# Second-half out-projection: raw first-half blocks rebuilt from resident SBUF splits, the first up-projection weight sums moved, and the filler rates retuned

A Trainium2 kernel in Tile, reviewed for correctness before it was run.

## The reference

~~~python
import jax, jax.numpy as jnp
from jax import lax
import numpy as np
D_MODEL = 1024
BATCH = 1
SEQ = 1024
DEPTH = 1
SB_HEADS = 8
SB_HEAD_DIM = 64
MLA_HEADS = 8
QK_NOPE_DIM = 64
QK_ROPE_DIM = 32
V_HEAD_DIM = 64
Q_LORA_RANK = 256
KV_LORA_RANK = 128
SB_WIDTH = SB_HEADS * SB_HEAD_DIM
MLA_WIDTH = MLA_HEADS * V_HEAD_DIM
D_MIX = SB_WIDTH + MLA_WIDTH
IN_COLS = 3 * SB_WIDTH + Q_LORA_RANK + KV_LORA_RANK + QK_ROPE_DIM
D_FF = 2816
CONV_WIDTH = 3
PLE_DIM = 256
Q_BLOCK = 128
ROPE_THETA = 10000.0
NORM_EPS = 1e-6
MAX_POS_OFFSET = 4096
kernel_name = 'hybrid_stickbreak_mla_block'
def rms_norm(x, gain):
    xf = x.astype(jnp.float32)
    y = xf * lax.rsqrt(jnp.mean(xf * xf, axis=-1, keepdims=True) + NORM_EPS)
    return (y * gain.astype(jnp.float32)).astype(x.dtype)
def rope_tables(positions, dtype):
    inv_freq = 1.0 / (ROPE_THETA ** (jnp.arange(0, QK_ROPE_DIM, 2, dtype=jnp.float32) / QK_ROPE_DIM))
    ang = positions.astype(jnp.float32)[..., None] * inv_freq
    return jnp.cos(ang).astype(dtype), jnp.sin(ang).astype(dtype)
def apply_rope(x, cos, sin):
    x1, x2 = jnp.split(x, 2, axis=-1)
    return jnp.concatenate([x1 * cos - x2 * sin, x2 * cos + x1 * sin], axis=-1)
def stick_breaking_attention(q, k, v):
    seq = q.shape[1]
    scale = SB_HEAD_DIM ** -0.5
    outs = []
    for start in range(0, seq, Q_BLOCK):
        end = start + Q_BLOCK
        z = jnp.einsum('bqhd,bkhd->bhqk', q[:, start:end], k[:, :end]).astype(jnp.float32) * scale
        t_idx = start + jnp.arange(Q_BLOCK)[:, None]
        s_idx = jnp.arange(end)[None, :]
        strict = s_idx < t_idx
        log_keep = jnp.where(strict, -jax.nn.softplus(z), 0.0)
        log_keep_after = lax.cumsum(log_keep, axis=3, reverse=True) - log_keep
        weights = jnp.where(strict, jnp.exp(jax.nn.log_sigmoid(z) + log_keep_after), 0.0)
        outs.append(jnp.einsum('bhqk,bkhd->bqhd', weights.astype(v.dtype), v[:, :end]))
    return jnp.concatenate(outs, axis=1)
def mla_attention(q_nope, q_rope, k_nope, k_rope, v):
    seq = q_nope.shape[1]
    scale = (QK_NOPE_DIM + QK_ROPE_DIM) ** -0.5
    outs = []
    for start in range(0, seq, Q_BLOCK):
        end = start + Q_BLOCK
        s = (jnp.einsum('bqhd,bkhd->bhqk', q_nope[:, start:end], k_nope[:, :end])
             + jnp.einsum('bqhd,bkd->bhqk', q_rope[:, start:end], k_rope[:, :end]))
        s = s.astype(jnp.float32) * scale
        causal = jnp.arange(end)[None, :] <= (start + jnp.arange(Q_BLOCK)[:, None])
        probs = jax.nn.softmax(jnp.where(causal, s, -jnp.inf), axis=-1)
        outs.append(jnp.einsum('bhqk,bkhd->bqhd', probs.astype(v.dtype), v[:, :end]))
    return jnp.concatenate(outs, axis=1)
def causal_depthwise_conv(u, w, b):
    c = u.shape[-1]
    y = lax.conv_general_dilated(u, w[:, None, :].astype(u.dtype), window_strides=(1,),
                                 padding=[(CONV_WIDTH - 1, 0)],
                                 dimension_numbers=('NWC', 'WIO', 'NWC'),
                                 feature_group_count=c)
    return y + b.astype(u.dtype)
def setup_inputs(seed: int = 0) -> dict:
    key = jax.random.key(seed)
    ks = jax.random.split(key, 24)
    f32 = jnp.float32
    def normal(k, shape, scale):
        return jax.random.normal(k, shape, f32) * scale
    def gain(k, shape):
        return 1.0 + 0.05 * jax.random.normal(k, shape, f32)
    L = DEPTH
    x = normal(ks[0], (BATCH, SEQ, D_MODEL), 1.0)
    p = normal(ks[1], (DEPTH, BATCH, SEQ, PLE_DIM), 1.0)
    offsets = jax.random.randint(ks[2], (BATCH, 1), 0, MAX_POS_OFFSET, dtype=jnp.int32)
    positions = offsets + jnp.arange(SEQ, dtype=jnp.int32)[None, :]
    return {
        'x': x,
        'p': p,
        'positions': positions,
        'w_in': normal(ks[3], (L, D_MODEL, IN_COLS), D_MODEL ** -0.5),
        'g_pre_mix': gain(ks[4], (L, D_MODEL)),
        'g_q_lat': gain(ks[5], (L, Q_LORA_RANK)),
        'w_q_up': normal(ks[6], (L, Q_LORA_RANK, MLA_HEADS * (QK_NOPE_DIM + QK_ROPE_DIM)), Q_LORA_RANK ** -0.5),
        'g_kv_lat': gain(ks[7], (L, KV_LORA_RANK)),
        'w_kv_up': normal(ks[8], (L, KV_LORA_RANK, MLA_HEADS * (QK_NOPE_DIM + V_HEAD_DIM)), KV_LORA_RANK ** -0.5),
        'g_grp_sb': gain(ks[9], (L, SB_WIDTH)),
        'g_grp_mla': gain(ks[10], (L, MLA_WIDTH)),
        'w_o': normal(ks[11], (L, D_MIX, D_MODEL), D_MIX ** -0.5),
        'g_post_mix': gain(ks[12], (L, D_MODEL)),
        'g_pre_ffn': gain(ks[13], (L, D_MODEL)),
        'w_up': normal(ks[14], (L, D_MODEL, 2 * D_FF), D_MODEL ** -0.5),
        'conv_w': normal(ks[15], (L, CONV_WIDTH, 2 * D_FF), CONV_WIDTH ** -0.5),
        'conv_b': normal(ks[16], (L, 2 * D_FF), 0.01),
        'w_down': normal(ks[17], (L, D_FF, D_MODEL), D_FF ** -0.5),
        'g_post_ffn': gain(ks[18], (L, D_MODEL)),
        'w_ple': normal(ks[19], (L, PLE_DIM, D_MODEL), PLE_DIM ** -0.5),
        'g_ple_gate': gain(ks[20], (L, D_MODEL)),
        'w_ple_gate': normal(ks[21], (L, D_MODEL, D_MODEL), D_MODEL ** -0.5),
        'b_ple_gate': normal(ks[22], (L, D_MODEL), 0.01),
        'g_post_ple': gain(ks[23], (L, D_MODEL)),
    }
def reference(x, p, positions, w_in, g_pre_mix, g_q_lat, w_q_up, g_kv_lat, w_kv_up,
              g_grp_sb, g_grp_mla, w_o, g_post_mix, g_pre_ffn, w_up, conv_w, conv_b,
              w_down, g_post_ffn, w_ple, g_ple_gate, w_ple_gate, b_ple_gate, g_post_ple):
    b, s, _ = x.shape
    cos, sin = rope_tables(positions, x.dtype)
    split_at = [SB_WIDTH, 2 * SB_WIDTH, 3 * SB_WIDTH,
                3 * SB_WIDTH + Q_LORA_RANK, 3 * SB_WIDTH + Q_LORA_RANK + KV_LORA_RANK]
    for i in range(DEPTH):
        h = rms_norm(x, g_pre_mix[i])
        proj = h @ w_in[i]
        sb_q, sb_k, sb_v, q_lat, kv_lat, k_rope = jnp.split(proj, split_at, axis=-1)
        o_sb = stick_breaking_attention(sb_q.reshape(b, s, SB_HEADS, SB_HEAD_DIM),
                                        sb_k.reshape(b, s, SB_HEADS, SB_HEAD_DIM),
                                        sb_v.reshape(b, s, SB_HEADS, SB_HEAD_DIM)).reshape(b, s, SB_WIDTH)
        q = (rms_norm(q_lat, g_q_lat[i]) @ w_q_up[i]).reshape(b, s, MLA_HEADS, QK_NOPE_DIM + QK_ROPE_DIM)
        q_nope, q_rope = jnp.split(q, [QK_NOPE_DIM], axis=-1)
        q_rope = apply_rope(q_rope, cos[:, :, None, :], sin[:, :, None, :])
        kv = (rms_norm(kv_lat, g_kv_lat[i]) @ w_kv_up[i]).reshape(b, s, MLA_HEADS, QK_NOPE_DIM + V_HEAD_DIM)
        k_nope, v_mla = jnp.split(kv, [QK_NOPE_DIM], axis=-1)
        k_rope = apply_rope(k_rope, cos, sin)
        o_mla = mla_attention(q_nope, q_rope, k_nope, k_rope, v_mla).reshape(b, s, MLA_WIDTH)
        mix = jnp.concatenate([rms_norm(o_sb, g_grp_sb[i]), rms_norm(o_mla, g_grp_mla[i])], axis=-1) @ w_o[i]
        x = x + rms_norm(mix, g_post_mix[i])
        h = rms_norm(x, g_pre_ffn[i])
        u = causal_depthwise_conv(h @ w_up[i], conv_w[i], conv_b[i])
        gate, val = jnp.split(u, 2, axis=-1)
        f = (jax.nn.gelu(gate, approximate=True) * val) @ w_down[i]
        x = x + rms_norm(f, g_post_ffn[i])
        e = p[i] @ w_ple[i]
        g = jax.nn.sigmoid(rms_norm(x, g_ple_gate[i]) @ w_ple_gate[i] + b_ple_gate[i])
        x = x + rms_norm(g * e, g_post_ple[i])
    return x
_drawn_inputs = setup_inputs
def setup_inputs(seed=0):
    import zlib
    import numpy as np
    out = dict(_drawn_inputs(seed))
    spreads = {}
    factors = {'conv_b': 7.687, 'g_ple_gate': 6.068, 'b_ple_gate': 64.0}
    for name, (base, spread) in spreads.items():
        noise = np.random.default_rng([zlib.crc32(name.encode()), seed]).standard_normal(out[name].shape)
        drawn = base * np.exp(spread * noise) if base else spread * noise
        out[name] = __import__('jax').numpy.asarray(drawn.astype(out[name].dtype))
    for name, factor in factors.items():
        out[name] = (out[name] * factor).astype(out[name].dtype)
    return out
~~~

## The kernel before

This version passed the check below.

Parts that the change does not touch are left out, as marked.

~~~python
import math
from contextlib import ExitStack
import concourse.bass as bass
import concourse.tile as tile
from concourse import mybir
from concourse.masks import make_identity
from concourse._compat import with_exitstack
F32 = mybir.dt.float32
F32R = mybir.dt.float32r
I32 = mybir.dt.int32
AF = mybir.ActivationFunctionType
ALU = mybir.AluOpType
AX = mybir.AxisListType
BF16 = mybir.dt.bfloat16
PSUM = bass.MemoryType.PSUM
P = 128
S = 1024
D = 1024
NT = 8
NK = 8
H = 512
HD = 64
DFF = 2816
NCH = DFF // P
EPS = 1e-6
NEG = -1.0e30
QL = 256
KVL = 128
ROPE = 32
LAT = QL + KVL + ROPE
QW = 96
MLA_SCALE = 96.0 ** -0.5
SB_RATE = 0.75
ML_RATE = (1.2, 0.8)
WO_RATE = (0.6, 0.6, 2.5)
AHEAD = 0.9
EMB_RATE = 1.0
LATER = (500, 0, 0, 2000)
NORM_GROUPS = (((0, 1), (2, 3)), ((0, 1, 2, 3),))
NORM_ACT = ((1, 3), ())
@with_exitstack
def tile_hybrid_block(ctx: ExitStack, tc: tile.TileContext, a: dict, out: bass.AP):
    nc = tc.nc
    act, dve, pool, pe, sp = nc.scalar, nc.vector, nc.gpsimd, nc.tensor, nc.sync
    const = ctx.enter_context(tc.tile_pool(name="const", bufs=1))
    stage = ctx.enter_context(tc.tile_pool(name="stage", bufs=1))
    dram = ctx.enter_context(tc.tile_pool(name="dram", bufs=1, space=bass.MemoryType.DRAM))
    o_dram = dram.tile([8, P, S], F32, name="o_dram")
    x1_dram = dram.tile([NT, P, D], F32, name="x1_dram")
    e_dram = dram.tile([NT, P, D], F32, name="e_dram")
    lat_dram = dram.tile([P, NT, LAT], F32, name="lat_dram")
    q_dram = dram.tile([4, P, NT, 2 * QW], F32, name="q_dram")
    k_dram = dram.tile([4, P, S], F32, name="k_dram")
    kr_dram = dram.tile([ROPE, S], F32, name="kr_dram")
    v_dram = dram.tile([P, NT, H], F32, name="v_dram")
    n0_dram = [dram.tile([2, P, H], F32, name=f"n0_dram{j}") for j in range(4)]
    p1_dram, u_dram = ([dram.tile([P, H], F32, name=f"{x}_dram{c}") for c in range(NCH)]
                       for x in ("p1", "u"))
    f_dram = [dram.tile([P, S], F32, name=f"f_dram{c}") for c in range(NCH)]
    ident = const.tile([P, P], F32, name="ident")
    make_identity(nc, ident)
    ident_r = const.tile([P, P], F32R, name="ident_r")
    ones_r = const.tile([P, 2], F32R, name="ones_r")
    mask_sb = const.tile([P, P], F32R, name="mask_sb")
    mask_ml = const.tile([P, P], F32R, name="mask_ml")
    one_f = const.tile([P, 2], F32, name="one_f")
# ... lines 67 to 69 left out
    def load_const(name, shape, dt=F32):
        t = const.tile(shape, dt, name="c_" + name)
# ... lines 72 to 77 left out
    def split(h, l, src, gain=None, on_pool=False):
        if gain is None:
            act.copy(h, src)
            (pool if on_pool else dve).tensor_tensor(l, src, h, ALU.subtract)
        else:
            act.activation(h, src, AF.Copy, scale=gain)
            dve.scalar_tensor_tensor(l, src, gain, h, ALU.mult, ALU.subtract)
    def load_w(src, width=512):
        w = stage.tile([P, 512], F32, tag="ws", name=nm("ws"), bufs=3)
        dst = w[:, :width]
        if len(src.shape) == 3:
            dst = dst.rearrange("p (a b) -> p a b", a=src.shape[1])
        sp.dma_start(dst, src)
        return w
    def split_w(src, width=512, gain=None, on_pool=False, where=None):
        w = load_w(src, width)
        wh = (where or stage).tile([P, 512], F32R, tag="wh", name=nm("wh"), bufs=4)
        wl = (where or stage).tile([P, 512], F32R, tag="wl", name=nm("wl"), bufs=4)
        split(wh[:, :width], wl[:, :width], w[:, :width], gain, on_pool)
        return wh, wl
    def mm3(ps, lh, ll, rh, rl, start, stop):
        pe.matmul(ps, lh, rh, start=start, stop=False)
        pe.matmul(ps, lh, rl, start=False, stop=False)
        pe.matmul(ps, ll, rh, start=False, stop=stop)
    def rstd_dve(small, ssq, count, n, tag, bufs=None):
        m = small.tile([P, n], F32, tag=tag + "m", name=nm(tag), bufs=bufs)
        y = small.tile([P, n], I32, tag=tag + "r", name=nm(tag), bufs=bufs)
        t = small.tile([P, n], F32, tag=tag + "t", name=nm(tag), bufs=bufs)
# ... lines 106 to 117 left out
    def rotate(eng, p_, x1, x2, cs, sn, shape):
        t = [p_.tile([P] + shape, F32, tag=f"rt{i}", name=nm("rt")) for i in range(2)]
# ... lines 120 to 125 left out
    cos_t = const.tile([P, NT, 16], F32, name="cos_t")
    sin_t = const.tile([P, NT, 16], F32, name="sin_t")
    class Fill:
# ... lines 129 to 134 left out
        def one(self):
# ... lines 136 to 145 left out
            tc.cur_priority -= later
        def step(self, amount=1.0):
            self.credit = self.credit + amount if self.gens else 0.0
            while self.credit >= 1.0 and self.gens:
# ... lines 150 to 162 left out
    def bank():
        return now["bank"]()
    def tmp(dt=F32):
        return now["tmp"](dt)
    big_a = ctx.enter_context(tc.tile_pool(name="big_a", bufs=2, reuse_waits="tile"))
    sb_scope = ExitStack()
    scope_b = ExitStack()
    big_b = scope_b.enter_context(tc.tile_pool(name="big_b", bufs=2, reuse_waits="tile"))
    ata = sb_scope.enter_context(tc.tile_pool(name="attn_a", bufs=1, side="right",
                                              reuse_waits="tile"))
    hTh = [p_.tile([P, 4, S], F32R, tag="b", name=nm("hTh")) for p_ in (big_a, big_b)]
    hTl = [p_.tile([P, 4, S], F32R, tag="b", name=nm("hTl")) for p_ in (big_a, big_b)]
    def sb_tiles(c):
        ks = [ata.tile([P, S], F32R, tag=tag, name=nm(tag), bufs=2) for tag in ("ka", "kb")]
        vt = [ata.tile([P, NT, P], F32R, tag="v", name=nm("v"), bufs=3) for _ in range(2)]
        return {"c": c, "k": ks, "v": vt}
    def w_in_block(ci, k4):
        return a["w_in"][ci, :, k4 * 4:k4 * 4 + 4, :]
    def project(ci, consume, ths=(0, 1), ws=None):
# ... lines 182 to 214 left out
    def to_v(tiles):
        def consume(th, ps):
            vr = ata.tile([P, H], F32, tag="vt", name=nm("vt"), bufs=2)
# ... lines 218 to 228 left out
    with tc.tile_pool(name="pre", bufs=1) as pre, \
            tc.tile_pool(name="prep", bufs=8, space=PSUM, reuse_waits="tile") as prep:
        def pbank(tag, bufs):
            return prep.tile([P, H], F32, tag=tag, name=nm("pm"), bufs=bufs)
        now["bank"] = lambda: pbank("mm", 5)
        xs = []
        def load_x(ts):
            for t in ts:
                xt = pre.tile([P, D], F32, tag="xt", name=nm("xt"), bufs=6)
# ... lines 238 to 243 left out
        posi = pre.tile([P, NT], I32, name="posi")
        pool.dma_start(posi, a["positions"])
        invf = pre.tile([P, 16], F32, name="invf")
# ... lines 247 to 252 left out
        for op_, dst in ((ALU.is_gt, mask_sb), (ALU.is_ge, mask_ml)):
            mf = pre.tile([P, P], F32, name=nm("mf"))
# ... lines 255 to 258 left out
        def normed(th):
            for ts in NORM_GROUPS[th]:
                n = len(ts)
                ssq = pre.tile([P, n], F32, tag=f"ssq{n}", name=nm("ssq"), bufs=2)
                for i, t in enumerate(ts):
                    junk = pre.tile([P, D], BF16, tag="junk", name=nm("junk"), bufs=1)
# ... lines 265 to 280 left out
        def split_of(w):
            wh = stage.tile([P, 512], F32R, tag="wh", name=nm("wh"), bufs=4)
            wl = stage.tile([P, 512], F32R, tag="wl", name=nm("wl"), bufs=4)
            split(wh, wl, w, None, True)
            return wh, wl
        posf = pre.tile([P, NT], F32, name="posf")
        ang = pre.tile([P, NT, 16], F32, name="ang")
        MAGIC = 12582912.0
# ... lines 289 to 297 left out
        def rotary():
# ... lines 299 to 301 left out
            for dst, off in ((sin_t, 0.0), (cos_t, 0.25)):
                kk = pre.tile([P, NT, 16], F32, tag="kk", name=nm("kk"), bufs=1)
                rr = pre.tile([P, NT, 16], F32, tag="rr", name=nm("rr"), bufs=1)
# ... lines 305 to 308 left out
                for c in parts:
                    pr = pre.tile([P, NT, 16], F32, tag="pr", name=nm("pr"), bufs=1)
# ... lines 311 to 317 left out
        wlh = pre.tile([P, NK, LAT], F32R, name="wlh")
        wll = pre.tile([P, NK, LAT], F32R, name="wll")
        lat = pre.tile([P, NT, LAT], F32, name="lat")
        def latents(th):
            ts = slice(th * 4, th * 4 + 4)
            lss = pre.tile([P, 4, 2], F32, tag="lss", name=nm("lss"), bufs=2)
            for j in range(4):
# ... lines 325 to 331 left out
                j2 = pre.tile([P, QL], BF16, tag="j2", name=nm("j2"), bufs=1)
# ... lines 333 to 368 left out
    atb = sb_scope.enter_context(tc.tile_pool(name="attn_b", bufs=1, side="right",
                                              reuse_waits="tile"))
    def tile4(tag, bufs):
        return atb.tile([P, S], F32R, tag=tag, name=nm(tag), bufs=bufs)
# ... lines 373 to 376 left out
    def weighted_sum(u, p_, ptr, pav, rate):
        g, w, v = u["g"], u["w"], u["v"]
        av = pav.tile([P, H], F32, tag="av", name=nm("av"))
# ... lines 380 to 387 left out
        for j in range(last + 1):
            lo = max(0, j - 4 * g) * P
            tr = nxt
            th = p_.tile([P, H], F32R, tag="th", name=nm("th"), bufs=2)
            tl = p_.tile([P, H], F32R, tag="tl", name=nm("tl"), bufs=2)
# ... lines 393 to 400 left out
        t_ = p_.tile([HD, H], F32, tag="tl", name=nm("tmp"), bufs=2)
# ... lines 402 to 431 left out
    def psum(name, bufs, side="left"):
        cm = tc.tile_pool(name=name, bufs=bufs, space=PSUM, side=side, reuse_waits="tile")
        return cm, cm.__enter__()
    def one_bank(pool_, tag):
        return pool_.tile([P, H], F32, tag=tag, name=nm(tag))
# ... lines 437 to 442 left out
    ptr = ctx.enter_context(tc.tile_pool(name="ptr", bufs=2, space=PSUM, reuse_waits="tile"))
    pav = ctx.enter_context(tc.tile_pool(name="pav", bufs=1, space=PSUM, reuse_waits="tile"))
    ppj = ctx.enter_context(tc.tile_pool(name="ppj", bufs=1, space=PSUM, reuse_waits="tile"))
# ... lines 446 to 448 left out
    now["tmp"] = lambda dt: atb.tile([P, H], dt, tag="lt", name=nm("lt"), bufs=4)
# ... lines 450 to 456 left out
    def mla_prepare(kv_only):
        if kv_only:
# ... lines 459 to 465 left out
            zs = big_a.tile([P, 4, H], F32R, tag="b", name="lkv")
# ... lines 467 to 503 left out
        for th in range(2):
            ls = lq[th]
            for t in range(4):
                qt = atb.tile([P, 8, QW], F32, tag="qt", name=nm("qt"), bufs=2)
# ... lines 508 to 523 left out
    high_q = [[atb.tile([P, H], F32R, name=f"qz{e}{i}") for i in range(3)] for e in range(2)]
# ... lines 525 to 531 left out
    for i in range(2):
        kc = atb.tile([P, S + 1], F32, tag="kc", name=f"kc{i}", bufs=2)
# ... lines 534 to 536 left out
    def sb_softmax(u):
# ... lines 538 to 540 left out
        for i in range(4 * g, 4 * g + 4):
# ... lines 542 to 546 left out
            for c0, c1 in pieces(n):
                sc = one_bank(py, "sc")[:, :c1 - c0]
                pe.matmul(sc, qz[:, zs], k[:, c0:c1], start=True, stop=False)
                pe.matmul(sc, q[:, qs], k[:, c0:c1], start=False, stop=c1 < n)
                if c1 == n:
# ... lines 552 to 557 left out
            dve.tensor_tensor(w[i], w[i], kc[:, S - n + 1:S + 1], ALU.mult)
            fill.step(SB_RATE)
            yield
    units = []
    def sb_pre(u):
        c, g, e = u["c"], u["g"], u["e"]
        if e == 0 and g == 0:
            fill.drain()
            sb_pre.o = atb.tile([P, S], F32, tag="o", name=nm("o"), bufs=1)
            if c < 3:
                z = sb_tiles(c + 1)
                pairs.append(z)
                for ci, f_ in ((c + 5, to_k), (c + 9, to_v), (c + 1, to_q)):
                    fill.add(project(ci, f_(z)), LATER[0])
            else:
                fill.add(mla_prepare(True), LATER[0])
        u["tiles"] = pairs[c]
        u["v"] = lambda j: pairs[c]["v"][e][:, j, :]
        u["out"] = sb_pre.o
        u["o"] = sb_pre.o[hs[e], g * H:(g + 1) * H]
        u["w"] = {i: atb.tile([P, (i + 1) * P], F32, tag=f"w{i}", name=nm(f"w{i}"))
                  for i in range(4 * g, 4 * g + 4)}
    for c in range(4):
        for e in range(2):
            for g in range(2):
                units.append({"c": c, "e": e, "g": g, "pre": sb_pre})
        units[-1]["post"] = lambda u: pool.dma_start(o_dram[u["c"]], u["out"])
    run_units(units, sb_softmax, atb, ptr, pav, (SB_RATE, SB_RATE))
    fill.drain()
    scope_b.close()
    x_cm.__exit__(None, None, None)
    mq_cm = tc.tile_pool(name="mla_q", bufs=1, reuse_waits="tile")
    mq = mq_cm.__enter__()
    x_cm, px = psum("px2", 1)
    now["bank"] = lambda: one_bank(ppj, "pj")
    sb_scope.close()
    shared = tc.tile_pool(name="shared", bufs=1, side="right", reuse_waits="tile")
    sh = shared.__enter__()
    def gain_row(name):
        t = sh.tile([P, D], F32, tag="gb", name=nm(name), bufs=2)
        sp.dma_start(t, a[name].to_broadcast([P, D]))
        return t
    def halves(p_):
        return [p_.tile([P, NK, H], F32R, tag="b", name=nm("bh")) for _ in range(2)]
    def group_ssq(src, sq, s, ps):
        act.activation(sq, src, AF.Square)
        dve.tensor_reduce(s[0], sq.rearrange("p c t -> p t c"), AX.X, ALU.add)
        split(s[1], s[2], s[0])
        pe.matmul(ps[:, :2], s[1], ones_r, start=True, stop=False)
        pe.matmul(ps[:, :2], s[2], ones_r, start=False, stop=True)
    def o_tile(c0, t):
        src = tmp().rearrange("p (c t) -> p c t", c=4)
        sp.dma_start(src, o_dram[c0:c0 + 4, :, t * P:(t + 1) * P].rearrange("c p t -> p c t"))
        return src
    def group_rstd(c0, ts):
        n = len(ts)
        ssm = sh.tile([P, n], F32, tag=f"ssm{n}", name=nm("ssm"))
        for j, t in enumerate(ts):
            src = o_tile(c0, t)
            sq = tmp().rearrange("p (c t) -> p c t", c=4)
            s_ = [sh.tile([P, P], dt, tag=f"s{i}", name=nm("s"))
                  for i, dt in enumerate((F32, F32R, F32R))]
            ps = bank()
            group_ssq(src, sq, s_, ps)
            dve.tensor_copy(ssm[:, j:j + 1], ps[:, 0:1])
            yield True
        return rstd_dve(sh, ssm, 512, n, f"rg{n}")
    def group_product(c0, ts, consume):
        for dh in range(2):
            ds_ = slice(dh * 512, dh * 512 + 512)
            wo = [split_w(a["w_o"][(c0 + c) * P:(c0 + c + 1) * P, ds_], 512,
                          g_grp[:, c0 + c:c0 + c + 1], where=now.get("wo")) for c in range(4)]
            yield True
            for j, t in enumerate(ts):
                src = o_tile(c0, t)
                oh = tmp(F32R).rearrange("p (c t) -> p c t", c=4)
                ol = tmp(F32R).rearrange("p (c t) -> p c t", c=4)
                act.copy(oh, src)
                pool.tensor_tensor(ol, src, oh, ALU.subtract)
                yield True
                ps = bank()
                for c in range(4):
                    pe.matmul(ps, oh[:, c], wo[c][0], start=c == 0, stop=False)
                    pe.matmul(ps, oh[:, c], wo[c][1], start=False, stop=False)
                yield
                for c in range(4):
                    pe.matmul(ps, ol[:, c], wo[c][0], start=False, stop=c == 3)
                consume(j, t, ds_, dh, ps)
                yield True
    def out_proj_sb(th, rows):
        ts = range(th * 4, th * 4 + 4)
        rsb = yield from group_rstd(0, ts)
        def consume(j, t, ds_, dh, ps):
            act.activation(rows[j][:, ds_], ps, AF.Copy, scale=rsb[:, j:j + 1])
        yield from group_product(0, ts, consume)
    def out_proj_mla(th, rows, h2):
        ts = range(th * 4, th * 4 + 4)
        rm = yield from group_rstd(4, ts)
        def consume(j, t, ds_, dh, ps):
            r = rows[j][:, ds_]
            dve.scalar_tensor_tensor(r, ps, rm[:, j:j + 1], r, ALU.mult, ALU.add)
        yield from group_product(4, ts, consume)
        hd_ = (slice(0, H), slice(H, D))
        def rstd_rows():
            ssq = sh.tile([P, 4], F32, tag="ssq", name=nm("ssq"), bufs=2)
            for j in range(4):
                junk = tmp().bitcast(BF16)
                act.activation(junk, rows[j], AF.Square, accum_out=ssq[:, j:j + 1])
            return rstd_dve(sh, ssq, D, 4, "rn", 2)
        r = rstd_rows()
        for j, t in enumerate(ts):
            dve.scalar_tensor_tensor(rows[j], rows[j], r[:, j:j + 1], g_post_mix, ALU.mult,
                                     ALU.mult)
            for h_ in hd_:
                xt = tmp()
                sp.dma_start(xt, a["x"][t * P:(t + 1) * P, h_])
                pool.tensor_tensor(rows[j][:, h_], rows[j][:, h_], xt, ALU.add)
            pool.dma_start(x1_dram[t], rows[j])
            yield "chain"
        r = rstd_rows()
        for j in range(4):
            for k4, h_ in enumerate(hd_):
                n = tmp()
                dve.scalar_tensor_tensor(n, rows[j][:, h_], r[:, j:j + 1], g_pre_ffn[:, h_],
                                         ALU.mult, ALU.mult)
                ps = bank() if th == 0 else one_bank(ptr, "tr")
                for k in range(4):
                    pe.transpose(ps[:, k * P:(k + 1) * P], n[:, k * P:(k + 1) * P], ident)
                if th == 0:
                    raw = tmp()
                    act.copy(raw, ps)
                    pool.dma_start(n0_dram[j][k4], raw)
                    d = [z[:, k4 * 4:k4 * 4 + 4, j * P:(j + 1) * P] for z in h2]
                    split(d[0], d[1], ps.rearrange("p (k t) -> p k t", k=4))
                    yield "chain"
                elif k4 == 0:
                    ps0 = ps
                else:
                    yield from combined(j, ps0, ps, h2)
    def combined(j, b12, b22, ts_):
        def out(i, src, on_pool=False):
            d = [z[:, :, j * P:(j + 1) * P] for z in ts_[i]]
            split(d[0], d[1], src.rearrange("p (k t) -> p k t", k=4), None, on_pool)
        def raw(k4):
            t = tmp()
            sp.dma_start(t, n0_dram[j][k4])
            return t
        b11 = raw(0)
        t1 = tmp()
        dve.tensor_tensor(t1, b12, b11, ALU.subtract)
        s22 = tmp()
        act.copy(s22, b22)
        t2 = tmp()
        pool.tensor_tensor(t2, s22, t1, ALU.subtract)
        t3 = tmp()
        dve.tensor_tensor(t3, s22, b12, ALU.subtract)
        out("t1", t1, True)
        yield "chain"
        out("t3", t3)
        b21 = raw(1)
        t4 = tmp()
        pool.tensor_tensor(t4, b21, t2, ALU.subtract)
        out("t2", t2)
        out("b22", b22)
        yield "chain"
        out("t4", t4, True)
        yield "chain"
    def embed(th, z):
        wple = [[split_w(a["w_ple"][k * P:(k + 1) * P, i * 512:(i + 1) * 512])
                 for k in range(2)] for i in range(2)]
        pt = []
        for i in range(2):
            t0 = th * H + i * 256
            pt.append(tmp().rearrange("p (t d) -> p t d", t=2))
            sp.dma_start(pt[i], a["p"][t0:t0 + 256, :].rearrange("(t p) d -> p t d", p=P))
        for j in range(2):
            ps = bank()
# ... lines 735 to 737 left out
            split(z[2 * j], z[2 * j + 1], ps)
        yield True
        for t in range(4):
            tk = slice(t * P, t * P + P)
            for i in range(2):
                ps = bank()
                for k in range(2):
                    mm3(ps, z[2 * k][:, tk], z[2 * k + 1][:, tk], wple[i][k][0],
                        wple[i][k][1], k == 0, k == 1)
                es = tmp()
                act.copy(es, ps)
                pool.dma_start(e_dram[th * 4 + t, :, i * 512:(i + 1) * 512], es)
                yield True
    def embed_early():
        z = big_a.tile([P, 4, H], F32R, tag="b", name="pe")
        yield from embed(0, [z[:, i] for i in range(4)])
    def embed_late():
        yield from embed(1, [sh.tile([P, H], F32R, tag=x, name=nm("pe"), bufs=b)
                             for x, b in (("uf", 3),) * 3 + (("t2", 6),)])
    def by_turns(a_, b_, rate):
        credit = 0.0
        for r in a_:
            credit += rate if r == "chain" else 0.0
            yield r
            while credit >= 1.0:
                credit -= 1.0
                yield next(b_, True)
        yield from b_
    def up_block(v, c, k4):
        return a["w_up"][v * NCH + c, :, k4 * 4:k4 * 4 + 4, :]
    def up_product(ps, w, b, start):
        for k in range(4):
# ... lines 770 to 775 left out
        for k in range(4):
            ks = slice(k * P, k * P + P)
            pe.matmul(ps, w[1][:, ks], b[0][:, k], start=False, stop=k == 3,
                      skip_group_check=not start)
    def up_sums(raw, s):
        a21, a22, a11 = (raw(1, 0), raw(1, 1), raw(0, 0))
        pool.tensor_tensor(s[0], a21, a22, ALU.add)
        pool.tensor_tensor(s[1], s[0], a11, ALU.subtract)
        pool.tensor_tensor(s[2], a11, a21, ALU.subtract)
        return (s[1], False), (s[0], False), (s[2], True), (a22, True)
    def up_sum_4(raw, s1, dst):
        pool.tensor_tensor(dst, raw(0, 1), s1, ALU.subtract)
        return ((dst, True),)
    def first_up_sums():
        s = [now["wo"].tile([P, 512], F32, tag="wh", name=nm("s"), bufs=4) for _ in range(3)]
        raw = lambda v, k4: load_w(up_block(v, 0, k4))
        some = up_sums(raw, s)
        def splits(slots):
            last = sh.tile([P, H], F32, tag="uf", name=nm("uf"), bufs=3)
            res = []
            for src, on_pool in some + up_sum_4(raw, s[1], last):
                w = [stage.tile([P, 512], F32R, tag=x, name=nm(x), bufs=4)
                     for x in ("wh", "wl")] if len(res) < 4 else [z[:, 0] for z in slots]
                split(w[0], w[1], src, None, on_pool)
                res.append(w)
            return res
        return splits
    def up_first(h2):
        todo = [(c, k4) for c in range(NCH) for k4 in range(2)]
        ready = []
        for c in range(NCH):
            ps = now["up"]()
            for k4 in range(2):
                while len(ready) < 3 and todo:
                    ready.append(split_w(up_block(0, todo[0][0], todo.pop(0)[1])))
                b = [z[:, k4 * 4:k4 * 4 + 4] for z in h2]
                yield from up_product(ps, ready.pop(0), b, k4 == 0)
                t = sh.tile([P, H], F32, tag="uf", name=nm("uf"), bufs=3)
                act.copy(t, ps)
                pool.dma_start((p1_dram, u_dram)[k4][c], t)
                yield True if k4 else None
            if c == NCH - 4:
                now["splits"] = first_up_sums()
    with tc.tile_pool(name="mla", bufs=1, side="right", reuse_waits="tile") as ml:
        now["up"] = bank
        now["tmp"] = lambda dt: sh.tile([P, H], dt, tag="t2", name=nm("t2"), bufs=6)
        kts = [[(mq if i < 2 else ml).tile([P, S], F32R, name=nm("kt")) for _ in range(2)]
               for i in range(3)]
        turn = {}
        def mt(tag, shape, dt, bufs):
# ... lines 826 to 828 left out
            return p_.tile(shape, dt, tag=f"{tag}{i}", name=nm(tag))
# ... lines 830 to 832 left out
        def load_q(pr):
            g, c = pr // 4, pr % 4
            t = mt("qld", [P, 4, 2 * QW], F32, 2)
            sp.dma_start(t, q_dram[c, :, 4 * g:4 * g + 4, :])
            loads["q", pr] = t
        def load_k(pr):
            g, c = pr // 4, pr % 4
            n = (g + 1) * H
            for e in range(2):
                t = mt("ld", [P, S], F32, 3)
                sp.dma_start(t[:HD, :n], k_dram[c, e * HD:(e + 1) * HD, :n])
                if 2 * pr + e - 8 * g < 3:
                    sp.dma_start(t[HD:QW, :n], kr_dram[:, :n])
                loads["k", 2 * pr + e] = t
        def load_v(pr):
            g, c = pr // 4, pr % 4
            n = 4 * g + 4
            t = mt("ld", [P, NT, P], F32, 3)
            sp.dma_start(t[:, :n], v_dram[:, :n, c * P:(c + 1) * P])
            loads["v", pr] = t
        def make_k(n):
# ... lines 854 to 857 left out
            h, l = kts[n % 3]
            act.copy(h[:rows, :w], t[:rows, :w])
            yield
            pool.tensor_tensor(l[:rows, :w], t[:rows, :w], h[:rows, :w], ALU.subtract)
            yield
        def make_v(n):
            t = loads["v", n // 2]
            e, j = n % 2, 4 * (n // 8) + 4
            z = ml.tile([P, NT, P], F32R, tag="v", name=nm("v"), bufs=3)
            src = t[:, :j, e * HD:(e + 1) * HD]
            act.copy(z[:, :j, :HD], src)
            pool.tensor_tensor(z[:, :j, HD:], src, z[:, :j, :HD], ALU.subtract)
            vs_[n] = z
            yield
        def make_q(n):
# ... lines 873 to 875 left out
            ps = ptr.tile([P, H], F32, tag="tr", name=nm("tr"))
# ... lines 877 to 883 left out
        def ml_pre(u):
# ... lines 885 to 887 left out
            if e == 0:
                ml_pre.o = ml.tile([P, H], F32, tag="o", name=nm("o"), bufs=2)
# ... lines 890 to 907 left out
            u["w"] = {i: (mq if first else ml).tile([P, (i + 1) * P], F32, tag=f"w{i % 4}",
# ... lines 909 to 915 left out
        whole = lambda p_: p_.tile([P, 2, H], F32, tag="sc2", name=nm("sc"))
        part = lambda: one_bank(py, "sc").rearrange("p (a b) -> p a b", a=1)
        score = (cycle([part, part, lambda: whole(px)]),
                 cycle([lambda: whole(px), lambda: whole(py_[0])]))
        def ml_softmax(u):
            g, w = u["g"], u["w"]
            (qh, ql), (kh, kl) = u["q"], u["k"]
            sm = stage.tile([P, 4], F32, tag="sm", name=nm("sm"), bufs=2)
            for i in range(4 * g, 4 * g + 4):
# ... lines 925 to 928 left out
                for m, (c0, c1) in enumerate(ps):
                    dst = sc[:, m, :c1 - c0]
                    pe.matmul(dst, qh[:QW, qs], kh[:QW, c0:c1], start=True, stop=False)
                    pe.matmul(dst, qh[:QW, qs], kl[:QW, c0:c1], start=False, stop=False)
                    pe.matmul(dst, ql[:QW, qs], kh[:QW, c0:c1], start=False, stop=c1 < n)
# ... lines 934 to 937 left out
                mx = stage.tile([P, 1], F32, tag="mx", name=nm("mx"), bufs=4)
                dve.tensor_reduce(mx, al, AX.XY, ALU.max, negate=True)
                act.activation(w[i].rearrange("p (a b) -> p a b", a=np_), al, AF.Exp, bias=mx,
                               accum_out=sm[:, i % 4:i % 4 + 1])
                prepare.step()
                fill.step(ML_RATE[g])
                yield
            rs = stage.tile([P, 4], F32, tag="rs", name=nm("rs"), bufs=2)
            dve.reciprocal(rs, sm)
            u["rs"] = [stage.tile([P, 4], F32R, tag="rs" + x, name=nm("rs"), bufs=2) for x in "hl"]
            dve.tensor_copy(u["rs"][0], rs)
            dve.tensor_tensor(u["rs"][1], rs, u["rs"][0], ALU.subtract)
        h2 = []
        def ml_post(u):
            if u["e"] == 1:
                g = u["g"]
                pool.dma_start(o_dram[4 + u["c"] // 2, :, g * H:(g + 1) * H], u["out"])
            if u["n"] == 7:
                h2.append(halves(big_a))
                fill.add(by_turns(out_proj_mla(0, rows0, h2[0]),
                                  embed_late(), EMB_RATE), LATER[2])
                fill.add(up_first(h2[0]), LATER[3])
        load_k(0)
        load_q(0)
# ... lines 962 to 967 left out
        rows0 = [sh.tile([P, D], F32, tag="s4", name=nm("row"), bufs=4) for _ in range(4)]
        fill.add(out_proj_sb(0, rows0), LATER[1])
        fill.add(embed_early(), LATER[1])
        units = [{"n": n, "c": n % 8, "e": n % 2, "g": n // 8, "pre": ml_pre, "post": ml_post}
                 for n in range(16)]
        run_units(units, ml_softmax, ml, ptr, pav, ML_RATE)
        fill.settle()
    mq_cm.__exit__(None, None, None)
    x_cm.__exit__(None, None, None)
    y_cm[0].__exit__(None, None, None)
    px = ctx.enter_context(tc.tile_pool(name="px3", bufs=2, space=PSUM, reuse_waits="tile"))
    py = ctx.enter_context(tc.tile_pool(name="py3", bufs=2, space=PSUM, side="right",
                                        reuse_waits="tile"))
    now["bank"] = cycle([lambda: one_bank(py, "mm"), lambda: one_bank(pav, "av"),
                         lambda: one_bank(ppj, "pj")])
    now["up"] = cycle([lambda: one_bank(px, "mm"), lambda: one_bank(px, "mm"),
                       lambda: one_bank(py, "mm")])
    tp_cm = tc.tile_pool(name="tp", bufs=1, reuse_waits="tile")
    tp = tp_cm.__enter__()
    tb = {i: [tp.tile([P, 4, H], F32R, name=i + x) for x in "hl"]
          for i in ("t1", "t2", "t3", "t4", "b22")}
    with tc.tile_pool(name="wo", bufs=1, side="right", reuse_waits="tile") as wo_:
        now["wo"] = wo_
        rows1 = [sh.tile([P, D], F32, tag="s4", name=nm("row"), bufs=4) for _ in range(4)]
        for _ in out_proj_sb(1, rows1):
            fill.step(WO_RATE[0])
        for r in out_proj_mla(1, rows1, tb):
            fill.step(WO_RATE[1 + (r == "chain")])
        fill.drain()
        slots = [big_a.tile([P, NK, H], F32R, tag="b", name=nm("ws")) for _ in range(2)]
        ready = now["splits"](slots)
    now["bank"] = cycle([lambda: one_bank(px, "mm"), lambda: one_bank(py, "mm"),
                         lambda: one_bank(pav, "av"), lambda: one_bank(px, "mm"),
                         lambda: one_bank(py, "mm"), lambda: one_bank(ppj, "pj")])
    shared.__exit__(None, None, None)
    with tc.tile_pool(name="up", bufs=1, side="right", reuse_waits="tile") as up:
# ... lines 1004 to 1010 left out
        def up_tile(tag, n, bufs):
            return up.tile([P, n], F32, tag=tag, name=nm(tag), bufs=bufs)
        def up_weights():
            for c in range(1, NCH):
                def raw(v, k4):
                    t = up_tile("wr", 512, 6)
                    sp.dma_start(t.rearrange("p (a b) -> p a b", a=4), up_block(v, c, k4))
                    return t
                s = [up_tile("s", 512, 4) for _ in range(4)]
                for src, on_pool in up_sums(raw, s) + up_sum_4(raw, s[1], s[3]):
                    yield up_split(src, on_pool)
        def conv(v, c, u):
            y = up_tile(f"y{v}", S, 2)
            ci = v * NCH + c
            act.activation(y, u, AF.Identity, bias=conv_b[:, ci:ci + 1], scale=conv_w[:, ci, 2:3])
            for d in (1, 2):
# ... lines 1027 to 1030 left out
        ready.append(next(weights))
        for c in range(NCH):
            p1 = up_tile("p1", H, 2)
            sp.dma_start(p1, p1_dram[c])
            u = [up_tile(f"u{v}", S, 2) for v in range(2)]
            sp.dma_start(u[0][:, :H], u_dram[c])
            py_, pz_ = bank(), bank()
            q = [up_tile(f"q{i}", H, 2) for i in range(2)]
            def times(ps, b, start=False):
                for _ in up_product(ps, ready.pop(0), tb[b], start):
                    pass
                ready.extend(w for w in [next(weights, None)] if w)
            times(py_, "t2", True)
            dve.tensor_tensor(q[0], p1, py_, ALU.add)
            times(pz_, "t1", True)
            times(py_, "t3")
            dve.tensor_tensor(q[1], p1, py_, ALU.add)
            dve.tensor_tensor(u[1][:, H:], q[1], pz_, ALU.add)
            times(py_, "t4")
            dve.tensor_tensor(u[1][:, :H], p1, py_, ALU.add)
            times(pz_, "b22")
            dve.tensor_tensor(u[0][:, H:], q[0], pz_, ALU.add)
            y = [conv(v, c, u[v]) for v in range(2)]
# ... lines 1054 to 1057 left out
    big_c = ctx.enter_context(tc.tile_pool(name="big_c", bufs=2, reuse_waits="tile"))
    rp = ctx.enter_context(tc.tile_pool(name="rows", bufs=1, reuse_waits="tile"))
    def bcast(name):
        t = rg.tile([P, D], F32, tag="gb", name=nm(name), bufs=3)
        sp.dma_start(t, a[name].to_broadcast([P, D]))
        return t
    def row_tile(s="row"):
        return rp.tile([P, D], F32, tag="row", name=nm(s), bufs=4)
    def xl_tile(src, n=D):
        t = rp.tile([P, n], F32, tag="xl", name=nm("xl"), bufs=4)
        sp.dma_start(t, src)
        return t
    def row_rstd(src):
        ssq = rp.tile([P, 1], F32, tag="ssq", name=nm("ssq"), bufs=4)
        junk = rp.tile([P, D], BF16, tag="junk", name=nm("junk"), bufs=1)
        act.activation(junk, src, AF.Square, accum_out=ssq)
        return rstd_dve(rp, ssq, D, 1, "rn", 4)
    def norm_transposed(row, t, dst):
        r = row_rstd(row)
        xs_ = rp.tile([P, D], F32, tag="xs", name=nm("xs"), bufs=2)
# ... lines 1078 to 1090 left out
    below = tc.tile_pool(name="below", bufs=1, side="right", reuse_waits="tile")
    below.__enter__().tile([P, 11 * S + H], F32, name="below")
    fpool = tc.tile_pool(name="fp", bufs=1, side="right", reuse_waits="tile")
    fp = fpool.__enter__()
    rg = ctx.enter_context(tc.tile_pool(name="gains", bufs=1, reuse_waits="tile"))
    late = {}
    def ffn_down(th):
        rows = [row_tile("fd") for _ in range(4)]
        for dh in range(2):
            ds_ = slice(dh * 512, dh * 512 + 512)
            banks = [bank() for _ in range(4)]
            for c in range(NCH):
                wh, wl = split_w(a["w_down"][c * P:(c + 1) * P, ds_])
                fh = fp.tile([P, H], F32R, tag="fh", name=nm("fh"), bufs=2)
                fl = fp.tile([P, H], F32R, tag="fl", name=nm("fl"), bufs=2)
                fr = fp.tile([P, H], F32, tag="fr", name=nm("fr"), bufs=4)
# ... lines 1107 to 1134 left out
    gp = ctx.enter_context(tc.tile_pool(name="gp", bufs=1, side="right", reuse_waits="tile"))
    wg = {}
    def gate_weights():
        for dh in range(2):
            for k in range(NK):
# ... lines 1140 to 1142 left out
                else:
                    w = stage.tile([P, 512], F32, tag="ws", name=nm("ws"), bufs=3)
                    sp.dma_start(w, src)
                    wh = gp.tile([P, 512], F32R, tag=f"gh{dh}{k}", name=nm("gh"))
                    wl = gp.tile([P, 512], F32R, tag=f"gl{dh}{k}", name=nm("gl"))
# ... lines 1148 to 1151 left out
    for t in range(NT):
# ... lines 1153 to 1158 left out
        ssq = rp.tile([P, 4], F32, tag="sqs", name=nm("sqs"), bufs=2)
        for n, (c0, c1) in enumerate(zip(cuts, cuts[1:])):
# ... lines 1161 to 1174 left out
            junk = rp.tile([P, H], BF16, tag="jnk", name=nm("junk"), bufs=1)
# ... lines 1176 to 1186 left out
def kernel(**inputs):
# ... lines 1188 to 1230 left out
    for name, v in arrays.items():
        v = np.ascontiguousarray(v)
        feed["in_" + name] = v
        aps[name] = nc.dram_tensor("in_" + name, v.shape, mybir.dt.from_np(v.dtype),
                                   kind="ExternalInput").ap()
    out = nc.dram_tensor("out_0_dram", (S, D), F32, kind="ExternalOutput").ap()
# ... lines 1237 to 1241 left out
~~~

## The change

The second token half needs the transposed, normalised first half to form its block combinations. Until now the first half was copied out of PSUM, stored in `n0_dram` and loaded back. The high and low float32r parts of that half already sit in `h2[0]`, so GpSimd adds them and the DRAM round trip goes away. The sums of the first up-projection weights move out of the filler to the point where the `wo` weights become free. The filler now advances faster during the reductions ("sums"), and slower during the products and the norm chain.

~~~diff
--- before.py
+++ after.py
@@ -31,9 +31,9 @@
 QW = 96
 MLA_SCALE = 96.0 ** -0.5
 SB_RATE = 0.75
 ML_RATE = (1.2, 0.8)
-WO_RATE = (0.6, 0.6, 2.5)
+WO_RATE = (0.5, 2.0)
 AHEAD = 0.9
 EMB_RATE = 1.0
 LATER = (500, 0, 0, 2000)
 NORM_GROUPS = (((0, 1), (2, 3)), ((0, 1, 2, 3),))
@@ -52,9 +52,8 @@
     q_dram = dram.tile([4, P, NT, 2 * QW], F32, name="q_dram")
     k_dram = dram.tile([4, P, S], F32, name="k_dram")
     kr_dram = dram.tile([ROPE, S], F32, name="kr_dram")
     v_dram = dram.tile([P, NT, H], F32, name="v_dram")
-    n0_dram = [dram.tile([2, P, H], F32, name=f"n0_dram{j}") for j in range(4)]
     p1_dram, u_dram = ([dram.tile([P, H], F32, name=f"{x}_dram{c}") for c in range(NCH)]
                        for x in ("p1", "u"))
     f_dram = [dram.tile([P, S], F32, name=f"f_dram{c}") for c in range(NCH)]
     ident = const.tile([P, P], F32, name="ident")
@@ -619,9 +618,9 @@
                   for i, dt in enumerate((F32, F32R, F32R))]
             ps = bank()
             group_ssq(src, sq, s_, ps)
             dve.tensor_copy(ssm[:, j:j + 1], ps[:, 0:1])
-            yield True
+            yield "sums"
         return rstd_dve(sh, ssm, 512, n, f"rg{n}")
     def group_product(c0, ts, consume):
         for dh in range(2):
             ds_ = slice(dh * 512, dh * 512 + 512)
@@ -656,8 +655,10 @@
         def consume(j, t, ds_, dh, ps):
             r = rows[j][:, ds_]
             dve.scalar_tensor_tensor(r, ps, rm[:, j:j + 1], r, ALU.mult, ALU.add)
         yield from group_product(4, ts, consume)
+        if th == 1:
+            now["splits"] = first_up_sums()
         hd_ = (slice(0, H), slice(H, D))
         def rstd_rows():
             ssq = sh.tile([P, 4], F32, tag="ssq", name=nm("ssq"), bufs=2)
             for j in range(4):
@@ -683,25 +684,23 @@
                 ps = bank() if th == 0 else one_bank(ptr, "tr")
                 for k in range(4):
                     pe.transpose(ps[:, k * P:(k + 1) * P], n[:, k * P:(k + 1) * P], ident)
                 if th == 0:
-                    raw = tmp()
-                    act.copy(raw, ps)
-                    pool.dma_start(n0_dram[j][k4], raw)
                     d = [z[:, k4 * 4:k4 * 4 + 4, j * P:(j + 1) * P] for z in h2]
                     split(d[0], d[1], ps.rearrange("p (k t) -> p k t", k=4))
                     yield "chain"
                 elif k4 == 0:
                     ps0 = ps
                 else:
-                    yield from combined(j, ps0, ps, h2)
-    def combined(j, b12, b22, ts_):
+                    yield from combined(j, ps0, ps, *h2)
+    def combined(j, b12, b22, first, ts_):
         def out(i, src, on_pool=False):
             d = [z[:, :, j * P:(j + 1) * P] for z in ts_[i]]
             split(d[0], d[1], src.rearrange("p (k t) -> p k t", k=4), None, on_pool)
         def raw(k4):
             t = tmp()
-            sp.dma_start(t, n0_dram[j][k4])
+            d = [z[:, k4 * 4:k4 * 4 + 4, j * P:(j + 1) * P] for z in first]
+            pool.tensor_tensor(t.rearrange("p (k t) -> p k t", k=4), d[0], d[1], ALU.add)
             return t
         b11 = raw(0)
         t1 = tmp()
         dve.tensor_tensor(t1, b12, b11, ALU.subtract)
@@ -786,10 +785,17 @@
     def up_sum_4(raw, s1, dst):
         pool.tensor_tensor(dst, raw(0, 1), s1, ALU.subtract)
         return ((dst, True),)
     def first_up_sums():
-        s = [now["wo"].tile([P, 512], F32, tag="wh", name=nm("s"), bufs=4) for _ in range(3)]
-        raw = lambda v, k4: load_w(up_block(v, 0, k4))
+        def kept(tag):
+            return now["wo"].tile([P, 512], F32, tag=tag, name=nm("s"), bufs=4)
+        def raw(v, k4):
+            if (v, k4) != (1, 1):
+                return load_w(up_block(v, 0, k4))
+            w = kept("wh")
+            sp.dma_start(w.rearrange("p (a b) -> p a b", a=4), up_block(v, 0, k4))
+            return w
+        s = [kept("wl") for _ in range(3)]
         some = up_sums(raw, s)
         def splits(slots):
             last = sh.tile([P, H], F32, tag="uf", name=nm("uf"), bufs=3)
             res = []
@@ -813,10 +819,8 @@
                 t = sh.tile([P, H], F32, tag="uf", name=nm("uf"), bufs=3)
                 act.copy(t, ps)
                 pool.dma_start((p1_dram, u_dram)[k4][c], t)
                 yield True if k4 else None
-            if c == NCH - 4:
-                now["splits"] = first_up_sums()
     with tc.tile_pool(name="mla", bufs=1, side="right", reuse_waits="tile") as ml:
         now["up"] = bank
         now["tmp"] = lambda dt: sh.tile([P, H], dt, tag="t2", name=nm("t2"), bufs=6)
         kts = [[(mq if i < 2 else ml).tile([P, S], F32R, name=nm("kt")) for _ in range(2)]
@@ -988,12 +992,12 @@
           for i in ("t1", "t2", "t3", "t4", "b22")}
     with tc.tile_pool(name="wo", bufs=1, side="right", reuse_waits="tile") as wo_:
         now["wo"] = wo_
         rows1 = [sh.tile([P, D], F32, tag="s4", name=nm("row"), bufs=4) for _ in range(4)]
-        for _ in out_proj_sb(1, rows1):
-            fill.step(WO_RATE[0])
-        for r in out_proj_mla(1, rows1, tb):
-            fill.step(WO_RATE[1 + (r == "chain")])
+        for r in out_proj_sb(1, rows1):
+            fill.step(WO_RATE[r in ("sums", "chain")])
+        for r in out_proj_mla(1, rows1, (h2[0], tb)):
+            fill.step(WO_RATE[r in ("sums", "chain")])
         fill.drain()
         slots = [big_a.tile([P, NK, H], F32R, tag="b", name=nm("ws")) for _ in range(2)]
         ready = now["splits"](slots)
     now["bank"] = cycle([lambda: one_bank(px, "mm"), lambda: one_bank(py, "mm"),
~~~

## The check

The check is the build for the chip, then a run in the instruction-level simulator with its race detector on. The run must end, and the outputs must be finite and agree with the reference within bounds. The ways it can end:

A. it passes
B. a data race: two accesses to the same memory (SBUF, PSUM or DRAM) that nothing orders, a PSUM bank conflict among them
C. a semaphore race: a wait that different increments can meet, or an increment or clear that is not ordered with a wait and can change what the wait sees
D. deadlock or hang: instructions wait on each other for ever, whether the build finds the cycle, the simulator stops, or the run times out
E. NaN or inf turns up in an output or on the way
F. wrong values: finite, but they differ from the reference by more than the check allows
G. a read of memory that was never written or still holds another tile's data, or an access out of bounds
H. the build refuses the kernel: no space, an operand or instruction that the hardware rules do not allow, or a check of the builder such as low-precision accumulation
I. the chip stops the program with an error

## The review, before the run

**`h2[0]` gains a reader.** Its two `big_a` tiles (tag "b", `bufs=2`) are written by `split(d[0], d[1], ps...)` in `out_proj_mla(0)`, for every `j` in 0..3 and both `k4`. That covers all eight k blocks and all 512 tokens.
- `combined` reads the same slice, `z[:, k4 * 4:k4 * 4 + 4, j * P:(j + 1) * P]`, viewed as `p k t`. This is the layout that the removed copy of `ps` held.
- The old DRAM load already needed `out_proj_mla(0)` to be traced first. `rows1` also reuses the "s4" slots of `rows0`. The MLA phase keeps the same rates.
- The next owners of the two slots are `slots`. They are created after both projection generators have ended and after `fill.drain()`. Tile therefore sees the GpSimd reads and the `up_first` matmuls before the first write in `splits`. No stale read or race follows.

**Arguments.** `(h2[0], tb)` unpacks through `*h2` into `first` (a list of two tiles) and `ts_` (the dict). The `th == 0` caller still passes a plain pair and never reaches `combined`.

**`wo` slots.** The last `group_product` fills four "wh" and four "wl" slots, and all its matmuls are traced before `first_up_sums()`. That call then takes three "wl" slots for `s` and one "wh" slot for block (1,1).
- Nothing allocates from `wo_` afterwards. `splits` uses `stage`, `sh` and `slots`, and runs inside the `with` block.
- Sizes match: 512 four-byte elements per partition. F32 tiles already shared the "wh" tag with F32R before.

**`ws` slots (3).** Blocks (1,0) and (0,0) are consumed at once by the three GpSimd sums. These sums write `wo` slots, which earlier matmuls free. Block (1,1) used to hold a `ws` slot until `splits`; it no longer does, so pressure falls. In `splits`, block (0,1) is loaded and consumed immediately. No slot release depends on a later write of the same tag.

**`t2` slots (6).** `combined` creates the same tiles in the same order; only the writer of `b11` and `b21` changes from DMA to GpSimd. Each of these two tiles has a single reader. The `th == 0` path uses one tile fewer per block.

**PSUM.** The pools take ptr 2, pav 1, ppj 1, px 2 and py 2, which is eight banks. `up_first` holds one bank at a time and the main product one, so the two py "mm" slots suffice under any filler rate. `ps0` and `ps` use the two ptr banks, which the filler does not touch in this phase.

**Filler rates.** `WO_RATE[r in ("sums", "chain")]` indexes 0 or 1 of a two-element tuple, including for `None` and `True`. By visible yields, the credit over both projections is about 21 + 53 = 74, against roughly 76 before. `fill.drain()` traces any remainder. `by_turns` tests only "chain", so "sums" behaves like `True` there. `now["splits"]` is always set, because `out_proj_mla(1)` is run to its end.

**Legality.** GpSimd reads two SBUF F32R operands and writes F32, all from partition 0 and none in PSUM; the Trainium skill's GPSIMD page forbids only PSUM here. Mixed F32/F32R GpSimd operands and three-dimensional patterns already occur in `split` and `make_v`. The new DMA has the same `p a b` shape as the one in `up_weights`.

**Numerics.** `h + l` replaces the exact value. What is lost is at most a rounding of the residual `l`, the same order as the `ll` term that the three-term products drop. It is also exactly the value that `up_first` multiplied.

**Least trusted place.** The moved `first_up_sums()` deserves it, because it mixes the `ws` and `wo` slots of the main stream with the low-priority filler. Traced in order, every wait points backwards. The hidden body of `Fill.one`, which now sees "sums", is the remaining unknown; it already receives "chain".

Chances: A 90%, B 1%, C 1%, D 3%, E 0.5%, F 1.5%, G 1%, H 1.5%, I 0.5%.

Forecast: A

## The result

The version passed the check.

## An earlier try

An earlier version of this change deadlocked:

~~~text
DeadlockException: Deadlock detected!
Tile wh_1391_5736 (needed by I-5738, InstActivation from kernel.py::82) is waiting for a slot of tag 'wh' of pool 'stage' (bufs=4); all of that tag's slots are held by wh_1320_5490, wh_1323_5496, wh_1326_5502, wh_1329_5508.
Tile ws_1399_5752 (needed by I-5753, InstDMACopy from kernel.py::89) is waiting for a slot of tag 'ws' of pool 'stage' (bufs=3); all of that tag's slots are held by ws_1390_5734, ws_1393_5740, ws_1396_5746.
Tile t2_1452_5922 (needed by I-5924, InstTensorCopy from kernel.py::634) is waiting for a slot of tag 't2' of pool 'shared' (bufs=6); all of that tag's slots are held by pe_1318_5487, t2_1420_5795, t2_1421_5796, t2_1440_5872, t2_1441_5873, t2_1451_5920.
If the tiles on a line above must be live at the same time, raise bufs= for their tag or give some of them another tag.
  line 1234, in kernel: with tile.TileContext(nc, schedule_with_timeline_sim=True) as tc:
~~~

From that version to this one:

~~~diff
--- before.py
+++ after.py
@@ -613,19 +613,19 @@
         ssm = sh.tile([P, n], F32, tag=f"ssm{n}", name=nm("ssm"))
         for j, t in enumerate(ts):
             src = o_tile(c0, t)
             sq = tmp().rearrange("p (c t) -> p c t", c=4)
             s_ = [sh.tile([P, P], dt, tag=f"s{i}", name=nm("s"))
                   for i, dt in enumerate((F32, F32R, F32R))]
             ps = bank()
             group_ssq(src, sq, s_, ps)
             dve.tensor_copy(ssm[:, j:j + 1], ps[:, 0:1])
-            yield "chain"
+            yield "sums"
         return rstd_dve(sh, ssm, 512, n, f"rg{n}")
     def group_product(c0, ts, consume):
         for dh in range(2):
             ds_ = slice(dh * 512, dh * 512 + 512)
             wo = [split_w(a["w_o"][(c0 + c) * P:(c0 + c + 1) * P, ds_], 512,
                           g_grp[:, c0 + c:c0 + c + 1], where=now.get("wo")) for c in range(4)]
             yield True
             for j, t in enumerate(ts):
                 src = o_tile(c0, t)
@@ -650,18 +650,20 @@
             act.activation(rows[j][:, ds_], ps, AF.Copy, scale=rsb[:, j:j + 1])
         yield from group_product(0, ts, consume)
     def out_proj_mla(th, rows, h2):
         ts = range(th * 4, th * 4 + 4)
         rm = yield from group_rstd(4, ts)
         def consume(j, t, ds_, dh, ps):
             r = rows[j][:, ds_]
             dve.scalar_tensor_tensor(r, ps, rm[:, j:j + 1], r, ALU.mult, ALU.add)
         yield from group_product(4, ts, consume)
+        if th == 1:
+            now["splits"] = first_up_sums()
         hd_ = (slice(0, H), slice(H, D))
         def rstd_rows():
             ssq = sh.tile([P, 4], F32, tag="ssq", name=nm("ssq"), bufs=2)
             for j in range(4):
                 junk = tmp().bitcast(BF16)
                 act.activation(junk, rows[j], AF.Square, accum_out=ssq[:, j:j + 1])
             return rstd_dve(sh, ssq, D, 4, "rn", 2)
         r = rstd_rows()
         for j, t in enumerate(ts):
@@ -778,20 +780,27 @@
         a21, a22, a11 = (raw(1, 0), raw(1, 1), raw(0, 0))
         pool.tensor_tensor(s[0], a21, a22, ALU.add)
         pool.tensor_tensor(s[1], s[0], a11, ALU.subtract)
         pool.tensor_tensor(s[2], a11, a21, ALU.subtract)
         return (s[1], False), (s[0], False), (s[2], True), (a22, True)
     def up_sum_4(raw, s1, dst):
         pool.tensor_tensor(dst, raw(0, 1), s1, ALU.subtract)
         return ((dst, True),)
     def first_up_sums():
-        s = [now["wo"].tile([P, 512], F32, tag="wl", name=nm("s"), bufs=4) for _ in range(3)]
-        raw = lambda v, k4: load_w(up_block(v, 0, k4))
+        def kept(tag):
+            return now["wo"].tile([P, 512], F32, tag=tag, name=nm("s"), bufs=4)
+        def raw(v, k4):
+            if (v, k4) != (1, 1):
+                return load_w(up_block(v, 0, k4))
+            w = kept("wh")
+            sp.dma_start(w.rearrange("p (a b) -> p a b", a=4), up_block(v, 0, k4))
+            return w
+        s = [kept("wl") for _ in range(3)]
         some = up_sums(raw, s)
         def splits(slots):
             last = sh.tile([P, H], F32, tag="uf", name=nm("uf"), bufs=3)
             res = []
             for src, on_pool in some + up_sum_4(raw, s[1], last):
                 w = [stage.tile([P, 512], F32R, tag=x, name=nm(x), bufs=4)
                      for x in ("wh", "wl")] if len(res) < 4 else [z[:, 0] for z in slots]
                 split(w[0], w[1], src, None, on_pool)
                 res.append(w)
@@ -805,20 +814,18 @@
             for k4 in range(2):
                 while len(ready) < 3 and todo:
                     ready.append(split_w(up_block(0, todo[0][0], todo.pop(0)[1])))
                 b = [z[:, k4 * 4:k4 * 4 + 4] for z in h2]
                 yield from up_product(ps, ready.pop(0), b, k4 == 0)
                 t = sh.tile([P, H], F32, tag="uf", name=nm("uf"), bufs=3)
                 act.copy(t, ps)
                 pool.dma_start((p1_dram, u_dram)[k4][c], t)
                 yield True if k4 else None
-            if c == NCH - 4:
-                now["splits"] = first_up_sums()
     with tc.tile_pool(name="mla", bufs=1, side="right", reuse_waits="tile") as ml:
         now["up"] = bank
         now["tmp"] = lambda dt: sh.tile([P, H], dt, tag="t2", name=nm("t2"), bufs=6)
         kts = [[(mq if i < 2 else ml).tile([P, S], F32R, name=nm("kt")) for _ in range(2)]
                for i in range(3)]
         turn = {}
         def mt(tag, shape, dt, bufs):
             i = turn.get(tag, 0)
             turn[tag] = (i + 1) % bufs
@@ -981,21 +988,21 @@
                        lambda: one_bank(py, "mm")])
     tp_cm = tc.tile_pool(name="tp", bufs=1, reuse_waits="tile")
     tp = tp_cm.__enter__()
     tb = {i: [tp.tile([P, 4, H], F32R, name=i + x) for x in "hl"]
           for i in ("t1", "t2", "t3", "t4", "b22")}
     with tc.tile_pool(name="wo", bufs=1, side="right", reuse_waits="tile") as wo_:
         now["wo"] = wo_
         rows1 = [sh.tile([P, D], F32, tag="s4", name=nm("row"), bufs=4) for _ in range(4)]
         for r in out_proj_sb(1, rows1):
-            fill.step(WO_RATE[r == "chain"])
+            fill.step(WO_RATE[r in ("sums", "chain")])
         for r in out_proj_mla(1, rows1, (h2[0], tb)):
-            fill.step(WO_RATE[r == "chain"])
+            fill.step(WO_RATE[r in ("sums", "chain")])
         fill.drain()
         slots = [big_a.tile([P, NK, H], F32R, tag="b", name=nm("ws")) for _ in range(2)]
         ready = now["splits"](slots)
     now["bank"] = cycle([lambda: one_bank(px, "mm"), lambda: one_bank(py, "mm"),
                          lambda: one_bank(pav, "av"), lambda: one_bank(px, "mm"),
                          lambda: one_bank(py, "mm"), lambda: one_bank(ppj, "pj")])
     shared.__exit__(None, None, None)
     with tc.tile_pool(name="up", bufs=1, side="right", reuse_waits="tile") as up:
         turn = [1]
~~~

## Which parts matter

Each of these was run through the same check:

- the change without its part at lines 35 to 35 (from `WO_RATE = (0.6, 0.6, 2.5)`) of the kernel before: passed the check

## Why

**The label "sums" is the repair that the earlier try's message fits.** That try yielded "chain" in `group_rstd` and died when slots were allocated. `by_turns` adds credit only through `credit += rate if r == "chain" else 0.0`, and `EMB_RATE` is 1.0. Each of the four reduction yields in `out_proj_mla(0)` would therefore have advanced `embed_late` by one step, before `group_product(4, ...)` was traced.

The message fits this in code order.
- `pe_1318` holds a `t2` slot, and only `embed_late` makes a "pe" tile there.
- The holders `wh_1320`, `wh_1323`, `wh_1326` and `wh_1329` follow it in steps of three. That is four `split_w` calls (ws, wh, wl), which matches `wple`.
- Later comes `wh_1391`. Its writer is the activation with `scale=gain`, so it is a `w_o` split. It asks for pool "stage", so `now["wo"]` was not yet set and this is the first half.

The `wple` tiles were created first, but their last readers come after the `w_o` splits. Embedding has nine yields; four would have been taken, which leaves five output steps for the later chain. Those steps need a bank and an `es` tile of tag `t2`, both behind those of `group_product`. Its `oh`/`ol` tiles hold `t2` until matmuls that need `wh_1391`. So the `w_o` split waits for `wple`, `wple` waits for late embedding steps, and those wait behind the product.

With `yield "sums"`, credit starts only at the chain after `consume`. All eight `w_o` splits are then traced before the first embedding step. The twelve chain yields cover the nine embedding yields.

**`first_up_sums()`.** All matmuls of the last `group_product` are traced before the call, so its three "wl" slots and one "wh" slot of `wo` are freed by earlier work. Block (1,1) no longer keeps one of three `ws` slots until `splits`.

The earlier try kept (1,1) in `ws`, and so did the kernel before. No tile in the message is traceable to that block: the three `ws` holders have the `w_o` numbering. The new label, the new place of the `first_up_sums()` call (the earlier try made it in `up_first`) and the move of (1,1) were not run apart, so whether the last two were needed is not settled.

**Reading `h2[0]` back.** `raw` adds `d[0]` and `d[1]` over the slice that `split` wrote, so layout and coverage agree. The next owners of those `big_a` slots, `slots`, are made after `fill.drain()`. Tile sees the adds and the `up_first` matmuls as earlier readers. Calling `splits` before the drain could have made its write to `slots` wait for `up_first` readers traced later; not run.

**Numerics.** `h + l` loses at most a rounding of `l` and one fp32 rounding of the sum. That is the order of the `ll` term the three-product scheme already drops, and the check accepted it.

**Rates.** With the old tuple, the two indexes reach 0.6 and 0.6, and that run passed. Credit is then about 46 instead of 74 over 30 + 46 yields. So both of these rate settings pass. Other rates are not run.

## On a chip

The pass does not show whether the rebuilt blocks are faster than the DRAM trip: the Trainium skill's SBUF page says a Vector instruction with two SBUF inputs contends with a GpSimd instruction that reads SBUF, and `combined` now issues more of the latter. Pool writes `b21` and then reads it for `t4` on the same partitions, so each Q7 core reads its own part, and the stale-read hazard that the skill's GPSIMD page describes is one across cores. How closely the simulator rounds F32R as the chip does rests on nothing shown.

## The review in hindsight

The forecast was right. The deciding step was short: "`by_turns` tests only "chain", so "sums" behaves like `True` there." That is the property whose absence fits the earlier deadlock.

The least-trusted place is not where the earlier try failed. The review put it at the moved `first_up_sums()`, while the earlier try stopped at first-half `w_o` splits, which are traced before that call. The yield label in `group_rstd`, shared by both halves and read by two visible consumers with different tests, is the edit that the message points to. The review settled its effect on `by_turns` in one sentence under the rates, and named "sums" again only for the hidden `Fill.one`.

The review did not work out what a "chain" there would have done to the four `wh` slots of "stage", and for this version it did not have to. The counts of four reduction yields, nine embedding yields and four slots were all visible.

The slot accounting for `wo`, the order of `slots` after `fill.drain()`, and the credit count of 74 against 76 stand.

## What to carry to other kernels

When generators interleave work by the value they yield, find every consumer that tests the value before renaming or reusing it. A label meant to speed up one stretch can start another generator earlier elsewhere. Then check that no generator is paused while it holds all slots of a tag that the running one must fill before the paused one resumes. Count the holder's remaining steps and place its last readers in code order, because a tile created early can still be released late.
